# A change to a kernel

A Trainium2 kernel in raw Bass. Each change is traced through the code before it is run; then its result is given, and at the end why.

## The inputs

From the reference program:

~~~python
D_MODEL = 1024
BATCH = 1
SEQ = 256
DEPTH = 2
N_MIXERS = 2
N_CONV_LAYERS = (DEPTH + 1) // 2
N_ATTN_LAYERS = DEPTH // 2
D_FF = 2816
CONV_WIDTH = 31
DIFF_HEAD_DIM = 64
N_DIFF_HEADS = D_MODEL // (2 * DIFF_HEAD_DIM)
Q_BLOCK = 128
EPS = 1e-6
kernel_name = "hybrid_conformer_conv_diff_attn_macaron"
_drawn_inputs = setup_inputs
def setup_inputs(seed: int = 0) -> dict:
    key = jax.random.key(seed)
    ks = jax.random.split(key, 24)
    D, F, W, H, d = D_MODEL, D_FF, CONV_WIDTH, N_DIFF_HEADS, DIFF_HEAD_DIM
    NC, NA = N_CONV_LAYERS, N_ATTN_LAYERS
    nrm = lambda k, shape, s: jax.random.normal(k, shape, jnp.float32) * s
    gain = lambda k, shape: 1.0 + nrm(k, shape, 0.02)
    return {
        "x": nrm(ks[0], (BATCH, SEQ, D), 1.0),
        "ffn_norm": gain(ks[1], (DEPTH, 2, D)),
        "ffn_w_in": nrm(ks[2], (DEPTH, 2, D, 2 * F), D ** -0.5),
        "ffn_w_out": nrm(ks[3], (DEPTH, 2, F, D), F ** -0.5),
        "mix_norm": gain(ks[4], (DEPTH, D)),
        "conv_w_in": nrm(ks[5], (NC, D, 2 * D), D ** -0.5),
        "conv_b_in": nrm(ks[6], (NC, 2 * D), 0.02),
        "conv_dw": nrm(ks[7], (NC, W, D), W ** -0.5),
        "conv_dw_b": nrm(ks[8], (NC, D), 0.02),
        "conv_ln_g": gain(ks[9], (NC, D)),
        "conv_ln_b": nrm(ks[10], (NC, D), 0.02),
        "conv_w_out": nrm(ks[11], (NC, D, D), D ** -0.5),
        "conv_b_out": nrm(ks[12], (NC, D), 0.02),
        "attn_w_qkv": nrm(ks[13], (NA, D, 3 * D), D ** -0.5),
        "attn_q_norm": gain(ks[14], (NA, d)),
        "attn_k_norm": gain(ks[15], (NA, d)),
        "attn_lq1": nrm(ks[16], (NA, d), 0.1),
        "attn_lk1": nrm(ks[17], (NA, d), 0.1),
        "attn_lq2": nrm(ks[18], (NA, d), 0.1),
        "attn_lk2": nrm(ks[19], (NA, d), 0.1),
        "attn_subln_g": gain(ks[20], (NA, 2 * d)),
        "attn_w_out": nrm(ks[21], (NA, D, D), D ** -0.5),
    }
def setup_inputs(seed=0):
    import zlib
    import numpy as np
    out = dict(_drawn_inputs(seed))
    spreads = {}
    factors = {'ffn_norm': 3.373,
     'mix_norm': 2.917,
     'conv_b_in': 3.73,
     'conv_ln_g': 3.484,
     'conv_ln_b': 3.742,
     'attn_q_norm': 7.459,
     'attn_k_norm': 7.827,
     'attn_subln_g': 6.488}
    for name, (base, spread) in spreads.items():
        noise = np.random.default_rng([zlib.crc32(name.encode()), seed]).standard_normal(out[name].shape)
        drawn = base * np.exp(spread * noise) if base else spread * noise
        out[name] = __import__('jax').numpy.asarray(drawn.astype(out[name].dtype))
    for name, factor in factors.items():
        out[name] = (out[name] * factor).astype(out[name].dtype)
    return out
~~~

## The kernel

This version passes the check below. Parts that the changes do not touch are left out, as marked.

~~~python
import math
from contextlib import ExitStack
import numpy as np
import concourse.bass as bass
from concourse import mybir
ALU = mybir.AluOpType
ACT = mybir.ActivationFunctionType
F32 = mybir.dt.float32
F32R = mybir.dt.float32r
AX_X = mybir.AxisListType.X
P = 128
D = 1024
T = 256
TT = T // P
KT = D // P
F = 2816
W = 31
PAD = W - 1
# ... lines 19 to 25 left out
CH = 256
FCH = F // CH
BANK = 512
UNIT = 2048
HALF = UNIT // 2
RAW = 3
RING = 6
AHEAD = 4
PIECED = 3
# ... lines 35 to 41 stand in the diff
ROWS = W + 3
PC = 64
GROUPS = (D - VK * P) // PC
SHIFTS = 16
LAG = SHIFTS - 1
HALVES = 2 * GROUPS
HALF_COLS = SHIFTS * PC
DIAG_RING = 4
STAGES = [("ffn", 0, 0, FCH), ("conv", 0, 0, 2 * D // BANK), ("ffn", 0, 1, FCH),
# ... lines 51 to 64 left out
CONV, ATTN = 1, 4
OUT_GROUPS = [(0, 4), (4, 2), (6, 2)]
POWERS = [("turn", 0, 0), ("turn", 1, 0), ("ln", 0, 0), ("turn", 2, 0), ("turn", 3, 0), ("turn", 4, 0)] \
    + [("qk", m, t) for m in range(4) for t in range(TT)] \
    + [("out", g, t) for g in range(len(OUT_GROUPS)) for t in range(TT)] + [("turn", 5, 0)]
POWER_AT = {key: n for n, key in enumerate(POWERS)}
# ... lines 71 to 81 left out
TAPS_DONE = [DVE_TILES * W - LATE - 2, DVE_TILES * W - LATE - 1, DVE_TILES * W]
def trunk(nc, x, ffn_norm, mix_norm, conv_b_in, conv_b_out,
          attn_q_norm, attn_k_norm, attn_lq1, attn_lk1, attn_lq2, attn_lk2, attn_subln_g,
          shape_ident, x_turned, shape_dist, conv_table, conv_diags, units, out):
    with ExitStack() as ctx:
        def sb(name, shape, dt=F32):
            return ctx.enter_context(nc.sbuf_tensor(name, shape, dt))
        def sem(name):
            return ctx.enter_context(nc.semaphore(name))
# ... lines 91 to 94 left out
        xg = sb("xg", [P, TT, D])
        gain = sb("gain", [P, 2, D])
        a_hi = sb("a_hi", [P, KT, T], F32R)
        a_lo = sb("a_lo", [P, KT, T], F32R)
        h_hi = sb("h_hi", [P, 2, 2, T], F32R)
        h_lo = sb("h_lo", [P, 2, 2, T], F32R)
        hs = sb("hs", [P, 2, TT, CH])
        hid, sil = hs[:, 0, :, :], hs[:, 1, :, :]
        ident = sb("ident", [P, P])[:, :]
# ... lines 104 to 107 left out
        exponent = sb("exponent", [P, 8])
        diags = sb("diags", [P, DIAG_RING, HALF_COLS])
        mix = sb("mix", [P, MIX])
        junk = mix[:, 0:2 * BANK].rearrange("p (t n) -> p t n", t=TT)
        acc = ctx.enter_context(nc.psum_tensor("acc", [P, 4, BANK], F32))
        pg = ctx.enter_context(nc.psum_tensor("pg", [P, 2, BANK], F32))
        pt = ctx.enter_context(nc.psum_tensor("pt", [P, 2, BANK], F32))
# ... lines 115 to 121 stand in the diff
        at += GROUPS * (LAG + P)
        gain0 = mix[:, at - KT:at]
        x_and_gain = mix[:, at - KT:at + KT * T]
        cv = mix[:, at:at + KT * T].rearrange("p (k n) -> p k n", k=KT)
        at += KT * T
        cv2 = cv[:, VK:KT, :].rearrange("p k (h n) -> p (k h) n", h=2)
        table = mix[:, at:at + KT * ROWS + GROUPS]
        chan = mix[:, at:at + KT * ROWS].rearrange("p (k w) -> p k w", k=KT)
        at += KT * ROWS
        group_b = mix[:, at:at + GROUPS]
# ... lines 132 to 139 stand in the diff
        at += 6
        warm = mix[:, at:at + 1]
        at += 1
        assert at <= MIX
        b_in = xg
        hT = cv[:, 0:2, :]
        xT = cv
        at = 0
        qT = mix[:, at:at + H * T].rearrange("p (h n) -> p h n", h=H)
        at += H * T
        kT = mix[:, at:at + H * T].rearrange("p (h n) -> p h n", h=H)
        at += H * T
        vv = mix[:, at:at + TT * D].rearrange("p (t n) -> p t n", t=TT)
        at += TT * D
        spread = diags.rearrange("p r n -> p (r n)")
        aT = spread[:, 0:AT_SLOTS * T].rearrange("p (s b n) -> p s b n", s=AT_SLOTS, b=TT)
        sc = spread[:, AT_SLOTS * T:(AT_SLOTS + 2 * SC_SLOTS) * T].rearrange("p (s c n) -> p s c n", s=SC_SLOTS, c=2)
        bias = hs[:, 1, :, :]
        o_sb = gain[:, 0, :].rearrange("p (t n) -> p t n", t=TT)
        small = mix[:, at:at + 448]
        at += 448
        assert at <= MIX
# ... lines 162 to 179 left out
        hi_done = sem("hi_done")
# ... lines 181 to 194 left out
        xg_ready = sem("xg_ready")
# ... lines 196 to 204 left out
        chunk_out = sem("chunk_out")
# ... lines 206 to 216 left out
        cv_taken = sem("cv_taken")
        bin_loaded = [sem("bin_loaded0"), sem("bin_loaded1")]
        sig_done = sem("sig_done")
# ... lines 220 to 222 left out
        u_placed = sem("u_placed")
        tap_done = sem("tap_done")
        product_done = sem("product_done")
        pair_summed = sem("pair_summed")
        c_turned = sem("c_turned")
        ln_b_set = sem("ln_b_set")
        ln_done = [sem(f"ln_done{j}") for j in range(KT // 2)]
        n_turned = sem("n_turned")
# ... lines 231 to 258 left out
            return c == FCH - 1 or s == 0 and c < FIRST_CHUNKS
        def out_factors(of, g, t):
            h0, count = OUT_GROUPS[g]
            return of[:, t, h0:h0 + count]
        def out_heads(of, g):
            h0, count = OUT_GROUPS[g]
# ... lines 265 to 273 stand in the diff
            return (pg[:, 1, :], pt[:, 0, :], pt[:, 1, :])[kt // 2 - 1][:, kt % 2 * T:(kt % 2 + 1) * T]
        @block.sync
        def _(sp):
            def load(n):
                if n >= RAW:
                    sp.wait_ge(lo_done, 2 * (n - RAW + 1))
# ... lines 280 to 289 left out
            def load_xt(i):
                cols = slice(KT + XT_PIECES[i - 1] * T if i else 0, KT + XT_PIECES[i] * T)
# ... lines 292 to 303 left out
            sp.dma_start(ident, shape_ident).then_inc(ident_loaded, 16)
            for n in range(PIECED, UNITS):
# ... lines 306 to 310 left out
                if n == UNIT0[CONV] + 12:
# ... lines 312 to 320 left out
        def _(pool):
            gains = [ffn_norm[0, 0], mix_norm[0], ffn_norm[0, 1], ffn_norm[1, 0], mix_norm[1], ffn_norm[1, 1]]
            def load_gain(n):
                pool.dma_start(gain[:, n % 2, :], gains[n].partition_broadcast(P)).then_inc(gain_loaded[n % 2], 16)
            def load_diags(h):
                pool.dma_start(diags[:, h, :], conv_diags[h]).then_inc(diag_loaded[h], 16)
            def sum_pair(p):
                n = min(2, W - 2 * p) * T
                pool.wait_ge(product_done, min(2 * p + 2, W))
                if p > 1:
                    pool.wait_ge(pair_summed, p - 1)
                nc.gpsimd.tensor_tensor(pair_sum[:, 0:n], pair_sum[:, 0:n], pair_at(p)[:, 0:n], ALU.add).then_inc(pair_summed, 1)
            def set_bias(h):
                if h >= 2:
                    pool.wait_ge(mx_done, 2 * h - 2)
                nc.gpsimd.tensor_scalar(bias[:, h % 2, :], dist, -2.0 ** (-8.0 * (h + 1) / H), None, ALU.mult).then_inc(bias_set, 1)
# ... lines 337 to 340 left out
            for n, (kind, a, t) in enumerate(POWERS):
                src, dst = {"turn": lambda: (msq[:, a, :], rstd[:, a, :]), "ln": lambda: (ln_v, ln_r),
                            "qk": lambda: (grp[:, t, :], grr[:, t, :]),
                            "out": lambda: (out_factors(gro, a, t), out_factors(grro, a, t))}[kind]()
                if kind == "qk" and a == t == 0:
                    pool.wait_ge(chunk_out, 2 * OUT0[ATTN])
# ... lines 347 to 349 left out
                if kind == "turn" and a == CONV:
                    for half in range(2):
                        pool.wait_ge(turned, 4 * (CONV - 1) + 2 * half + 2)
# ... lines 353 to 357 left out
                if kind == "qk" and t == 1:
                    for h in ([2], [3], [4, 5, 6, 7], [])[a]:
                        set_bias(h)
                if kind == "turn" and a == 0:
                    pool.wait_ge(hi_done, 2 * 12)
                    load_gain(1)
                    pool.wait_ge(hi_done, 2 * 14)
                    pool.dma_start(dist[:, :], shape_dist).then_inc(dist_loaded, 16)
# ... lines 366 to 376 stand in the diff
                        pool.wait_ge(hi_done, 2 * (20 + 2 * h))
                        load_diags(h)
                if kind == "turn" and a == CONV:
                    for p in range(1, PAIRS):
                        sum_pair(p)
                    pool.wait_ge(pair_summed, PAIRS - 1)
# ... lines 383 to 388 stand in the diff
                    with nc.allow_non_contiguous_dma(reason="per-feature vectors, once"):
                        for c in range(2):
                            for b, v in enumerate((attn_q_norm, attn_k_norm)):
                                pool.dma_start(gq[c * DH:(c + 1) * DH, b:b + 1],
                                               v[0].rearrange("(d a) -> d a", a=1)).then_inc(at_loaded, 16)
                        pool.dma_start(gs, attn_subln_g[0].rearrange("(d a) -> d a", a=1)).then_inc(at_loaded, 16)
                    for b, v in enumerate((attn_lq1, attn_lk1, attn_lq2, attn_lk2)):
                        pool.dma_start(lam4[:, b, :], v[0].partition_broadcast(P)).then_inc(at_loaded, 16)
        @block.tensor
        def _(pe):
            def unit_ready(n, i=0):
                pe.wait_ge(lo_done, 2 * (n + 1) + i * 2 * RING)
            def products(dst, stat_hi, stat_lo, moves, first, last, begins, ends=None, rests=None):
                for j, (m_hi, _) in enumerate(moves):
                    mm = pe.matmul(dst[j], stat_hi, m_hi, start=first, stop=False)
                    if begins and j == 0:
                        mm.then_inc(unit_begun, 1)
                for j, (_, m_lo) in enumerate(moves):
                    pe.matmul(dst[j], stat_hi, m_lo, start=False, stop=False)
                if rests is not None:
                    pe.wait_ge(s_lo_done, rests)
                for j, (m_hi, _) in enumerate(moves):
                    mm = pe.matmul(dst[j], stat_lo, m_hi, start=False, stop=last)
                    if ends is not None:
                        mm.then_inc(ends, 1)
            def first_unit(n, part, banks, hooks={}, i=0, norm=None):
# ... lines 415 to 418 left out
                if norm is not None:
                    pieces.sort(key=lambda piece: piece[1])
                for j, (k, t) in enumerate(pieces):
                    if j in hooks:
                        hooks[j]()
                    if norm is not None and k == 0:
                        pe.wait_ge(a_lo_done, 4 * norm + 2 * part + t + 1)
# ... lines 426 to 433 left out
                    products([banks[t]], a_hi[:, kt, tok], a_lo[:, kt, tok], [(hi[:, cols], lo[:, cols])],
                             kt == 0, end, j == 0, chunk_done if end else None)
            def early_unit(n, banks):
                for k in range(4):
# ... lines 438 to 443 left out
                    pe.wait_ge(hi_done if k % 2 else even_hi_done, 2 * n + k // 2 + 1)
# ... lines 445 to 482 left out
            def turn(r, half, t):
                pe.wait_ge(xg_ready, 4 * (r - 1) + 2 * half + t + 1)
                if half:
                    pe.wait_ge(a_lo_done, 4 * r + t + 1)
                for k in range(4):
                    mm = pe.transpose(pt[:, t, k * P:(k + 1) * P], xg[:, t, half * BANK + k * P:half * BANK + (k + 1) * P], ident)
# ... lines 489 to 493 left out
            def enter(s, banks):
# ... lines 495 to 498 left out
                turn(s, 0, 1)
                first_unit(UNIT0[s], 0, banks, {5: lambda: turn(s, 1, 0), 6: lambda: turn(s, 1, 1)}, norm=s)
                first_unit(UNIT0[s] + 1, 1, banks, norm=s)
            def ffn(s):
# ... lines 503 to 505 left out
                def turn_gated(c):
                    if s == c == 0:
                        pe.wait_ge(ident_loaded, 16)
                    pe.wait_ge(chunk_out, 2 * (o0 + c + 1))
                    for k in range(2):
                        for t in range(TT):
                            mm = pe.transpose(pt[:, 0, (2 * k + t) * P:(2 * k + t + 1) * P],
                                              hid[:, t, k * P:(k + 1) * P], ident)
# ... lines 514 to 519 left out
                def chunk(c, i, first):
                    if c > 1:
                        pe.wait_ge(chunk_out, 2 * (o0 + c) + i * 4)
# ... lines 523 to 538 left out
            def conv(s):
                u, c0 = UNIT0[s], CHUNK0[s]
                chunks = STAGES[s][3]
                def turn_u(c):
                    pe.wait_ge(chunk_out, 2 * (c0 + c + 1))
                    if c >= 2:
                        pe.wait_ge(u_placed, 2 * c - 2)
                    for k in range(2):
                        for t in range(TT):
                            mm = pe.transpose(pt[:, c % 2, (2 * k + t) * P:(2 * k + t + 1) * P],
                                              hid[:, t, k * P:(k + 1) * P], ident)
                    mm.then_inc(u_turned, 1)
                for c in range(chunks):
                    banks = [(acc if c % 2 else pg)[:, t, :] for t in range(TT)]
                    if c >= 2:
                        pe.wait_ge(chunk_out, 2 * (c0 + c - 1))
                    if c == 0:
                        enter(s, banks)
# ... lines 557 to 567 stand in the diff
                            pe.wait_ge(diag_loaded_again[h % DIAG_RING], 16 * (h // DIAG_RING))
                        for i in range(SHIFTS // 2):
                            b = h % 2 * (SHIFTS // 2) + i
                            mm = pe.matmul(sums(g), diags[:, h % DIAG_RING, i * P:(i + 1) * P],
                                           up2[:, g, LAG - b:LAG - b + P], start=b == 0, stop=b == SHIFTS - 1)
                        mm.then_inc(diag_used, 1)
                def turn_group(g):
                    pe.wait_ge(cv_taken, g + 1)
                    k, half = VK + g // 2, g % 2
                    at = k % 2 * P + half * PC
                    return pe.transpose(by_parity(k // 2)[:, :, at:at + PC], cv2[:, g, :], ident)
                def turn_tile(k):
                    if k < DVE_TILES:
                        pe.wait_ge(tap_done, TAPS_DONE[k | 1 if k < 2 else k])
                    else:
                        pe.wait_ge(pair_summed, PAIRS)
                    for i in range(2):
                        mm = pe.transpose(by_parity(k // 2)[:, i, k % 2 * P:(k % 2 + 1) * P],
                                          cv[:, k, :].rearrange("p (m i) -> p i m", i=2)[:, i, :], ident)
                    return mm
                pe.wait_ge(pad_zero, 2)
                taps(0)
                taps(1)
                turn_u(chunks - 1)
                taps(2)
                taps(3)
                pe.wait_ge(u_placed, KT)
                taps(4)
                taps(5)
                for g in range(3):
                    turn_group(g)
                turn_group(3).then_inc(c_turned, 1)
# ... lines 600 to 611 stand in the diff
                        for i in range(2):
                            mm = pe.transpose(norm_turn(2 * j + k)[:, i * P:(i + 1) * P],
                                              xg[:, i, (2 * j + k) * P:(2 * j + k + 1) * P], ident)
                    mm.then_inc(n_turned, 1)
                def keep_warm(count):
                    spare = w_hi[(u + 2 * chunks) % RING]
# ... lines 618 to 627 stand in the diff
                    if w == 0:
                        hooks[2] = lambda: pe.wait_ge(act_done, 2)
                        hooks[3] = lambda: norm_back(2)
                    if w == 1:
                        hooks[1] = lambda: norm_back(3)
                    second_unit(s, u + 2 * chunks + w, a_left(w), w == 0, False, hooks, by_tile=w == 0, rests=2 * w + 1)
                pe.wait_ge(s_lo_done, KT)
                second_unit(s, u + 2 * chunks + KT // 2 - 1, a_left(KT // 2 - 1), False, True)
            def attn(s):
# ... lines 637 to 642 left out
                def turn_q(m, t):
                    pe.wait_ge(qn_done, TT * m + t + 1)
                    pt_free(t)
                    for k in range(GROUP):
                        mm = pe.transpose(pt[:, t, k * P:(k + 1) * P],
                                          xg[:, 0, t * BANK + k * P:t * BANK + (k + 1) * P], ident)
# ... lines 649 to 663 left out
                def turn_p(n):
                    pe.wait_ge(pr_done, n + 1)
                    pt_free(0)
                    for b in range(n % TT + 1):
                        mm = pe.transpose(pt[:, 0, b * P:(b + 1) * P], sc[:, n % SC_SLOTS, 0, b * P:(b + 1) * P], ident)
                    mm.then_inc(p_turned, 1)
                    reads[0]["p"] = n + 1
                def values(n):
# ... lines 672 to 675 left out
                    for b in range(t + 1):
                        mm = pe.matmul(pt[:, 1, 0:P], aT[:, n % AT_SLOTS, b, :], vv[:, b, h * P:(h + 1) * P],
# ... lines 678 to 680 left out
                def turn_o(g, t):
                    pe.wait_ge(on_done, TT * g + t + 1)
                    pt_free(t)
                    for k in range(OUT_GROUPS[g][1]):
                        mm = pe.transpose(pt[:, t, k * P:(k + 1) * P], out_heads(o_sb[:, t, :], g)[:, k * P:(k + 1) * P], ident)
# ... lines 686 to 730 left out
        def _(act):
            def round_half(n, half, i=0):
                if half == 0:
                    act.wait_ge(raw_ready[n % RAW], 16 * (n // RAW + (n % RAW >= PIECED)) + i * (16 * RING // RAW))
                    if n >= RING:
                        act.wait_ge(unit_begun, n - RING + 2 + i * RING)
                cols = slice(half * HALF, (half + 1) * HALF)
                nc.scalar.copy(w_hi[n % RING][:, cols], raw[n % RAW][:, cols]).then_inc(hi_done, 1)
# ... lines 739 to 745 left out
            def turn(r, half, t):
                act.wait_ge(turned, 4 * (r - 1) + 2 * half + t + 1)
                nc.scalar.copy(a_hi[:, 4 * half:4 * half + 4, t * P:(t + 1) * P],
                               pt[:, t, :].rearrange("p (k n) -> p k n", k=4)).then_inc(a_hi_done, 1)
# ... lines 750 to 766 left out
            def ffn(s):
                f, u, c0 = FFN0[s], UNIT0[s], CHUNK0[s]
                def gate(c, i=0):
                    for t in range(TT):
                        act.wait_ge(chunk_done, 2 * (c0 + c) + t + 1 + i * 4)
# ... lines 772 to 774 left out
                def hidden(c, i=0):
                    act.wait_ge(hid_turned, FCH * f + c + 1 + i * 2)
                    nc.scalar.copy(h_hi[:, c % 2, :, :].rearrange("p k n -> p (k n)"),
                                   pt[:, 0, :] if by_tensor(s, c) else hT.rearrange("p k n -> p (k n)")).then_inc(h_hi_done, 1)
                if s == 0:
# ... lines 780 to 784 left out
                    def quarter(n, k):
                        act.wait_ge(quarter_ready[n][k], 16)
                        cols = slice(k * BANK, (k + 1) * BANK)
                        nc.scalar.copy(w_hi[n][:, cols], raw[n][:, cols]).then_inc(hi_done if k % 2 else even_hi_done, 1)
# ... lines 789 to 796 left out
                    round_half(3, 0)
                    round_half(3, 1)
# ... lines 799 to 805 left out
                act.wait_ge(power_done, POWER_AT["turn", s, 0] + 1)
# ... lines 807 to 833 left out
            def conv(s):
                u, c0 = UNIT0[s], CHUNK0[s]
                chunks = STAGES[s][3]
                def place(c):
                    act.wait_ge(u_turned, c + 1)
                    for k in (2 * c, 2 * c + 1):
                        src = pt[:, c % 2, k % 2 * T:(k % 2 + 1) * T]
                        if k < VK:
                            mm = nc.scalar.copy(up[:, k, PAD:PAD + T], src)
                        else:
                            for half in range(2):
                                for i in range(2):
                                    mm = nc.scalar.copy(up2[i * PC:(i + 1) * PC, 2 * (k - VK) + half, LAG:LAG + P],
                                                        src[half * PC:(half + 1) * PC, :].rearrange("p (m i) -> p i m", i=2)[:, i, :])
                        mm.then_inc(u_placed, 1)
# ... lines 849 to 864 stand in the diff
                            if j == 0:
                                mm = nc.scalar.activation(dst, src, ACT.Identity, bias=chan[:, DVE_TILES, W:W + 1], scale=weight)
                            else:
                                mm = nc.scalar.activation(dst, src, ACT.Copy, scale=weight)
                            mm.then_inc(product_done, 1)
                act.wait_ge(table_loaded, 16)
                enter(s)
# ... lines 872 to 892 stand in the diff
                for i in range(2):
# ... lines 894 to 901 stand in the diff
                                             ACT.Silu, bias=chan[:, kt, W + 2:W + 3], scale=chan[:, kt, W + 1:W + 2]).then_inc(done, 1)
                for kt in range(KT):
                    silu(kt)
                for w in range(1, 4):
                    tick(u + 2 * chunks + w)
            def attn(s):
                u, c0 = UNIT0[s], CHUNK0[s]
                def take(c, t):
                    act.wait_ge(chunk_done, 2 * (c0 + c) + t + 1)
# ... lines 911 to 918 left out
                    nc.scalar.activation(xg[:, 0, t * BANK:(t + 1) * BANK], src, ACT.Copy, scale=rstd[:, s, t:t + 1])
                    nc.scalar.activation(xg[:, 1, t * BANK:(t + 1) * BANK], src, ACT.Square,
                                         scale=rstd[:, s, t:t + 1]).then_inc(qkv_out, 1)
                def place_q(m, t):
# ... lines 923 to 925 left out
                    for a, dst in enumerate((qT, kT)):
                        mm = nc.scalar.activation(dst[:, PAIR * m:PAIR * (m + 1), t * P:(t + 1) * P],
                                                  pt[:, t, a * CH:(a + 1) * CH].rearrange("p (k n) -> p k n", k=PAIR), ACT.Copy,
# ... lines 929 to 937 left out
                def place_p(n):
# ... lines 939 to 942 left out
                    nc.scalar.copy(aT[:, n % AT_SLOTS, :, :].rearrange("p b n -> p (b n)")[:, 0:keys],
                                   pt[:, 0, 0:keys]).then_inc(p_placed, 1)
                def place_o(n):
# ... lines 946 to 948 left out
                    nc.scalar.activation(o_sb[:, t, k * P:(k + 1) * P], pt[:, 1, 0:P], ACT.Copy,
                                         scale=rs[:, n % 8, 0:1]).then_inc(o_placed, 1)
                def squares(g, t):
# ... lines 952 to 955 left out
                    nc.scalar.activation(out_heads(xg[:, 1, t * BANK:(t + 1) * BANK], g), out_heads(o_sb[:, t, :], g),
                                         ACT.Square).then_inc(osq_done, 1)
                def round_o(g, t):
                    h0, count = OUT_GROUPS[g]
                    act.wait_ge(on_turned, TT * g + t + 1)
                    nc.scalar.activation(a_hi[:, h0:h0 + count, t * P:(t + 1) * P],
                                         pt[:, t, 0:count * P].rearrange("p (k n) -> p k n", k=count), ACT.Copy,
                                         scale=gs).then_inc(o_hi_done, 1)
                enter(s)
                round_half(u + 5, 0)
                act.wait_ge(power_done, POWER_AT["turn", s, 0] + 1)
# ... lines 967 to 1078 left out
        def _(dve):
# ... lines 1080 to 1086 left out
            def rest_half(n, half, i=0):
                dve.wait_ge(hi_done, 2 * n + half + 1 + i * 2 * RING)
                cols = slice(half * HALF, (half + 1) * HALF)
                nc.vector.tensor_tensor(w_lo[n % RING][:, cols], raw[n % RAW][:, cols],
                                        w_hi[n % RING][:, cols].bitcast(F32), ALU.subtract).then_inc(lo_done, 1)
# ... lines 1092 to 1098 left out
            def update(r, half, t, scale):
                cols = slice(half * BANK, (half + 1) * BANK)
                dve.wait_ge(acc_done, 4 * (r - 1) + 2 * half + t + 1)
                nc.vector.scalar_tensor_tensor(out=xs[:, t, cols], in0=acc[:, 2 * t + half, :], scalar=scale,
                                               in1=xs[:, t, cols], op0=ALU.mult, op1=ALU.add).then_inc(x_ready, 1)
            def times_gain(r, half, t):
# ... lines 1105 to 1107 left out
                nc.vector.tensor_tensor(xg[:, t, cols], xs[:, t, cols], gain[:, r % 2, cols], ALU.mult).then_inc(xg_ready, 1)
            def turn_rest(r, half, t):
                dve.wait_ge(a_hi_done, 4 * r + 2 * half + t + 1)
                dst = (slice(None), slice(4 * half, 4 * half + 4), slice(t * P, (t + 1) * P))
                nc.vector.tensor_tensor(a_lo[dst], pt[:, t, :].rearrange("p (k n) -> p k n", k=4),
                                        a_hi[dst].bitcast(F32), ALU.subtract).then_inc(a_lo_done, 1)
            def token_factors(r):
                dve.wait_ge(ss_done, 4 * (r + 1))
                link(nc.vector.tensor_tensor(msq[:, r, :], ss[:, r, :, 0], ss[:, r, :, 1], ALU.add))
                nc.vector.tensor_scalar(msq[:, r, :], msq[:, r, :], 1.0 / D, EPS, ALU.mult, ALU.add).then_inc(mean_done, 1)
            def enter(s, scale):
                if s == 0:
                    def tile(kt):
# ... lines 1121 to 1123 left out
                        nc.vector.scalar_tensor_tensor(out=a_lo[:, kt, :], in0=xT[:, kt, :], scalar=gain0[:, kt:kt + 1],
                                                       in1=a_hi[:, kt, :].bitcast(F32), op0=ALU.mult, op1=ALU.subtract)                             .then_inc(a_lo_done if kt % 2 else tile_lo_done, 1)
                    def quarter(n, k):
                        if k % 2:
                            dve.wait_ge(hi_done, 2 * n + k // 2 + 1)
# ... lines 1129 to 1131 left out
                        nc.vector.tensor_tensor(w_lo[n][:, cols], raw[n][:, cols], w_hi[n][:, cols].bitcast(F32),
                                                ALU.subtract).then_inc(lo_done if k % 2 else even_lo_done, 1)
# ... lines 1134 to 1159 left out
                rest_half(n, 1)
            def ffn(s):
                f, u, c0, o0 = FFN0[s], UNIT0[s], CHUNK0[s], OUT0[s]
                def gated(c, i=0):
                    for t in range(TT):
                        dve.wait_ge(silu_done, 2 * (FCH * f + c) + t + 1 + i * 4)
                        src = pg[:, t, CH:2 * CH] if c else acc[:, 2 * t, CH:2 * CH]
                        nc.vector.scalar_tensor_tensor(out=hid[:, t, :], in0=src,
                                                       scalar=rstd[:, s, t:t + 1], in1=sil[:, t, :],
                                                       op0=ALU.mult, op1=ALU.mult).then_inc(chunk_out, 1)
                def turn_hidden(c, i=0):
                    dve.wait_ge(chunk_out, 2 * (o0 + c + 1) + i * 4)
                    for a in range(4):
                        for b in range(4):
                            mm = nc.vector.transpose(
                                hT[b * 32:(b + 1) * 32, :, :].rearrange("p k (t n) -> p k t n", t=TT)[:, :, :, a * 32:(a + 1) * 32],
                                hid[a * 32:(a + 1) * 32, :, :].rearrange("p t (k n) -> p k t n", k=2)[:, :, :, b * 32:(b + 1) * 32])
                    mm.then_inc(hid_turned, 1)
                def hidden(c, i=0):
                    dve.wait_ge(h_hi_done, FCH * f + c + 1 + i * 2)
                    nc.vector.tensor_tensor(h_lo[:, c % 2, :, :].rearrange("p k n -> p (k n)"),
                                            pt[:, 0, :] if by_tensor(s, c) else hT.rearrange("p k n -> p (k n)"),
                                            h_hi[:, c % 2, :, :].rearrange("p k n -> p (k n)").bitcast(F32),
                                            ALU.subtract).then_inc(h_lo_done, 1)
                if s:
                    tick(u + 1)
                power_ready("turn", s, 0)
# ... lines 1187 to 1217 left out
            def conv(s):
                u, c0 = UNIT0[s], CHUNK0[s]
                chunks = STAGES[s][3]
                def glu(c):
                    src = acc if c % 2 else pg
                    dve.wait_ge(bin_loaded[c * CH // BANK], 16)
                    for t in range(TT):
                        dve.wait_ge(chunk_done, 2 * (c0 + c) + t + 1)
                        nc.vector.scalar_tensor_tensor(
                            out=ab[:, t, :].rearrange("p (g n) -> p g n", g=2),
# ... lines 1228 to 1236 stand in the diff
                    return cv[:, k, :]
                def tap(k, j):
                    if j == 0:
                        dve.wait_ge(u_placed, k + 1)
                        mm = nc.vector.tensor_scalar(cv[:, k, :], up[:, k, 0:T], chan[:, k, 0:1], chan[:, k, W:W + 1],
                                                     ALU.mult, ALU.add)
                    else:
                        dve.wait_ge(tap_done, tapped[k])
                        mm = nc.vector.scalar_tensor_tensor(out=dve_sum(k, j), in0=up[:, k, j:j + T], scalar=chan[:, k, j:j + 1],
                                                            in1=dve_sum(k, j - 1), op0=ALU.mult, op1=ALU.add)
# ... lines 1247 to 1258 left out
                power_ready("turn", s, 0)
# ... lines 1260 to 1265 left out
                both(AT_CHUNK[0], AT_CHUNK[0] + 3)
                tick(u + 4)
                both(AT_CHUNK[0] + 3, AT_CHUNK[1])
                glu(2)
                both(AT_CHUNK[1], AT_CHUNK[2])
                tick(u + 5)
                glu(3)
# ... lines 1273 to 1288 stand in the diff
                link(mm)
                nc.vector.tensor_scalar(ln_v, mv[:, :, 1], EPS, None, ALU.add).then_inc(mean_done, 1)
                power_ready("ln", 0, 0)
                nc.vector.scalar_tensor_tensor(out=ln_b, in0=mv[:, :, 0], scalar=-1.0, in1=ln_r,
                                               op0=ALU.mult, op1=ALU.mult).then_inc(ln_b_set, 1)
                def norm(j):
                    for i in range(2):
                        nc.vector.tensor_scalar(xg[:, i, j * T:(j + 1) * T], by_parity(j)[:, i, :], mv[:, i, 0:1],
                                                ln_r[:, i:i + 1], ALU.subtract, ALU.mult).then_inc(ln_done[j], 1)
                def rest(kt):
                    dve.wait_ge(s_hi_done, kt + 1)
# ... lines 1300 to 1314 stand in the diff
                link(mm)
                for w in range(3):
                    tick(u + 2 * chunks + w)
            def attn(s):
                u = UNIT0[s]
                def lambdas():
                    dve.wait_ge(at_loaded, 16 * 9)
                    link(nc.vector.tensor_scalar(gq[:, 0:1], gq[:, 0:1], DH ** -0.5, None, ALU.mult))
                    for a in range(2):
                        link(nc.vector.tensor_tensor(lprod, lam4[:, 2 * a, :], lam4[:, 2 * a + 1, :], ALU.mult))
# ... lines 1325 to 1330 left out
                def halves(a):
                    return xg[:, a, :].rearrange("p (t n) -> p t n", t=TT)
                def norm(scaled, factors, n, done):
                    g = factors.shape[-1]
                    factors = factors.rearrange("p (g a) -> p g a", a=1).to_broadcast([P, g, n])
                    scaled = scaled.rearrange("p (g d) -> p g d", d=n)
                    nc.vector.tensor_tensor(scaled, scaled, factors, ALU.mult).then_inc(done, 1)
                def mean_squares(squared, g, n, under):
                    link(nc.vector.reduce_sum(g, squared.rearrange("p (g d) -> p g d", d=n), AX_X))
                    nc.vector.tensor_scalar(g, g, under / n, under * EPS, ALU.mult, ALU.add).then_inc(mean_done, 1)
                def mean_qk(m, t):
                    dve.wait_ge(qkv_out, 2 * Q_AND_K[m] + t + 1)
                    mean_squares(halves(1)[:, t, :], grp[:, t, :], DH, 1.0)
                def norm_qk(m, t):
                    power_ready("qk", m, t)
                    norm(halves(0)[:, t, :], grr[:, t, :], DH, qn_done)
                def mean_out(g, t):
                    dve.wait_ge(osq_done, TT * g + t + 1)
                    mean_squares(out_heads(halves(1)[:, t, :], g), out_factors(gro, g, t), P, (1.0 - LAMBDA_INIT) ** -2)
                def norm_out(g, t):
                    power_ready("out", g, t)
                    norm(out_heads(o_sb[:, t, :], g), out_factors(grro, g, t), P, on_done)
# ... lines 1353 to 1364 left out
                def combined(n):
# ... lines 1366 to 1370 left out
                    link(nc.vector.tensor_scalar(f, rs[:, n % 8, 1:2], sm[:, slot, 0:1], nlam, ALU.mult, ALU.mult))
                    nc.vector.scalar_tensor_tensor(out=sc[:, slot, 0, 0:keys], in0=sc[:, slot, 1, 0:keys],
                                                   scalar=f, in1=sc[:, slot, 0, 0:keys],
                                                   op0=ALU.mult, op1=ALU.add).then_inc(pr_done, 1)
                def rest_o(g, t):
# ... lines 1376 to 1378 left out
                    nc.vector.scalar_tensor_tensor(out=a_lo[dst], in0=pt[:, t, 0:count * P].rearrange("p (k n) -> p k n", k=count),
                                                   scalar=gs, in1=a_hi[dst].bitcast(F32), op0=ALU.mult,
                                                   op1=ALU.subtract).then_inc(o_lo_done, 1)
# ... lines 1382 to 1483 left out
def weight_units(ffn_w_in, ffn_w_out, conv_w_in, conv_w_out, attn_w_qkv, attn_w_out):
    def halves(w):
# ... lines 1486 to 1492 left out
    for s, (kind, layer, which, chunks) in enumerate(STAGES):
# ... lines 1494 to 1504 left out
def conv_layouts(dw, dw_b, ln_g, ln_b):
# ... lines 1506 to 1509 left out
    taps = dw[::-1, VK * P:].reshape(W, GROUPS, PC)
# ... lines 1511 to 1533 left out
        args.append(nc.dram_tensor(name, a.shape, F32, kind="ExternalInput").ap())
# ... lines 1535 to 1537 left out
        args.append(nc.dram_tensor(name, a.shape, mybir.dt.from_np(a.dtype), kind="ExternalInput").ap())
# ... lines 1539 to 1545 left out
~~~

## The check

Each version is built for the chip and then run in the instruction-level simulator with its race detector on. The run must end, and the outputs must be finite and agree with the reference within bounds. A version can fail by a data race, a semaphore race, a deadlock, NaN or inf, wrong values, a read of memory that it has not written, or a refusal by the build. The simulator fills memory that was never written with NaN and refuses most reads of bytes that still belong to an earlier tile.

## Change 1, to the kernel above

~~~diff
--- before.py
+++ after.py
@@ -35,7 +35,7 @@
 WARM = 10
 XT_PIECES = [1, 2, 4, 8]
 FIRST_CHUNKS = 3
-MIX = 7552
+MIX = 7568
 VK = 4
 DVE_TILES = 3
 PAIRS = -(-W // 2)
@@ -115,7 +115,6 @@
         at = 0
         ab = mix[:, at:at + TT * BANK].rearrange("p (t n) -> p t n", t=TT)
         at += TT * BANK
-        sg = sil
         up = mix[:, at:at + VK * (PAD + T)].rearrange("p (k n) -> p k n", k=VK)
         at += VK * (PAD + T)
         up2 = mix[:, at:at + GROUPS * (LAG + P)].rearrange("p (g n) -> p g n", g=GROUPS)
@@ -132,8 +131,8 @@
         at += GROUPS
         b_out = mix[:, at:at + D]
         at += D
-        bn = mix[:, at:at + 48].rearrange("p (t a s) -> p t a s", t=2, a=4)
-        at += 48
+        bn = mix[:, at:at + 60].rearrange("p (t a s) -> p t a s", t=2, a=5)
+        at += 60
         mv = mix[:, at:at + 4].rearrange("p (t a) -> p t a", t=2)
         at += 4
         ln_v, ln_r, ln_b = mix[:, at:at + 2], mix[:, at + 2:at + 4], mix[:, at + 4:at + 6]
@@ -265,9 +264,11 @@
             return of[:, h0 % GROUP * P:(h0 % GROUP + count) * P]
         def by_parity(j):
             return (pg, pt)[j // 2][:, j % 2, :].rearrange("p (i n) -> p i n", i=2)
+        def gates(c, t):
+            return pt[:, c % 2, t * CH:(t + 1) * CH]
         pair_sum = sil.rearrange("p t n -> p (t n)")
         def pair_at(p):
-            return gain[:, 1, p % 2 * 2 * T:(p % 2 + 1) * 2 * T] if p else pair_sum
+            return gain[:, p // 2 % 2, p % 2 * 2 * T:(p % 2 + 1) * 2 * T] if p else pair_sum
         def norm_turn(kt):
             if kt < 2:
                 return acc[:, 2 + kt, 0:T]
@@ -366,11 +367,8 @@
                     pool.dma_start(table, conv_table).then_inc(table_loaded, 16)
                     pool.wait_ge(hi_done, 2 * 16)
                     pool.dma_start(b_out, conv_b_out[0].partition_broadcast(P)).then_inc(b_out_loaded, 16)
-                if kind == "turn" and a < 4 and a != CONV:
-                    if a:
-                        pool.wait_ge(xg_ready, 4 * a)
-                    else:
-                        pool.wait_ge(hi_done, 2 * 18)
+                if kind == "turn" and CONV < a < 4:
+                    pool.wait_ge(xg_ready, 4 * a)
                     load_gain(a + 2)
                 if kind == "turn" and a == 0:
                     for h in range(DIAG_RING):
@@ -383,6 +381,7 @@
                     nc.gpsimd.tensor_tensor(cv[:, DVE_TILES, :], pair_sum[:, 0:T], pair_sum[:, T:2 * T], ALU.add) \
                         .then_inc(pair_summed, 1)
                     pool.wait_ge(pair_summed, PAIRS)
+                    load_gain(a + 1)
                     load_gain(a + 2)
                 if kind == "turn" and a == CONV + 1:
                     pool.wait_ge(x_ready, 4 * (CONV + 1))
@@ -557,11 +556,11 @@
                     else:
                         first_unit(u + 2 * c, 0, banks, {4: lambda: turn_u(c - 1)})
                         first_unit(u + 2 * c + 1, 1, banks)
-                def taps(g):
+                def taps(g, halves=(0, 1)):
                     pe.wait_ge(u_placed, VK + g // 2 + 1)
                     if g >= 2:
                         pe.wait_ge(cv_taken, g - 1)
-                    for h in (2 * g, 2 * g + 1):
+                    for h in (2 * g + half for half in halves):
                         if h < DIAG_RING:
                             pe.wait_ge(diag_loaded[h], 16)
                         else:
@@ -600,12 +599,19 @@
                 taps(6)
                 turn_tile(0)
                 turn_tile(1).then_inc(c_turned, 1)
-                taps(7)
+                taps(7, (0,))
                 turn_tile(2)
                 turn_tile(3).then_inc(c_turned, 1)
-                for g in range(4, 7):
+                for g in range(4, 6):
                     turn_group(g)
+                turn_group(6).then_inc(c_turned, 1)
+                taps(7, (1,))
                 turn_group(7).then_inc(c_turned, 1)
+                def norm_tile(kt):
+                    pe.wait_ge(ln_done[0], 2 * kt + 2)
+                    for i in range(2):
+                        mm = pe.transpose(norm_turn(kt)[:, i * P:(i + 1) * P], xg[:, i, kt * P:(kt + 1) * P], ident)
+                    mm.then_inc(n_turned, 1)
                 def norm_back(j):
                     pe.wait_ge(ln_done[j], 2)
                     for k in range(2):
@@ -618,10 +624,10 @@
                     for _ in range(count):
                         pe.matmul(acc[:, 1, :], spare[:, 0:P], spare[:, 0:BANK], start=True, stop=True)
                 unit_ready(u + 2 * chunks)
-                keep_warm(13)
-                norm_back(0)
+                keep_warm(11)
+                norm_tile(0)
+                norm_tile(1)
                 norm_back(1)
-                keep_warm(1)
                 for w in range(KT // 2 - 1):
                     hooks = {0: lambda w=w: pe.wait_ge(s_hi_done, 2 * w + 1),
                              1 if w == 0 else 2: lambda w=w: pe.wait_ge(s_hi_done, 2 * w + 2)}
@@ -849,16 +855,16 @@
                 def sigmoids(c):
                     for t in range(TT):
                         act.wait_ge(ab_done, 2 * c + t + 1)
-                        nc.scalar.activation(sg[:, t, :], ab[:, t, CH:2 * CH], ACT.Sigmoid).then_inc(sig_done, 1)
+                        nc.scalar.activation(gates(c, t), ab[:, t, CH:2 * CH], ACT.Sigmoid).then_inc(sig_done, 1)
                 def take(g):
                     act.wait_ge(diag_used, 2 * (g + 1))
                     nc.scalar.activation(cv2[:, g, :], sums(g), ACT.Identity, bias=group_b[:, g:g + 1]).then_inc(cv_taken, 1)
                 def products(p0, p1):
                     if p0 == 0:
-                        act.wait_ge(chunk_out, 2 * (c0 + chunks))
+                        act.wait_ge(u_placed, DVE_TILES + 1)
                     for p in range(p0, p1):
-                        if p >= 3:
-                            act.wait_ge(pair_summed, p - 2)
+                        if p >= 5:
+                            act.wait_ge(pair_summed, p - 4)
                         for j in range(2 * p, min(2 * p + 2, W)):
                             dst, src = pair_at(p)[:, j % 2 * T:(j % 2 + 1) * T], up[:, DVE_TILES, j:j + T]
                             weight = chan[:, DVE_TILES, j:j + 1]
@@ -872,21 +878,24 @@
                 for c in range(chunks):
                     if c:
                         tick(u + 2 * c, 0, lambda: place(c - 1))
+                    if c == chunks - 1:
+                        products(0, 3)
                     tick(u + 2 * c + 1)
                     if c < chunks - 1:
                         sigmoids(c)
+                products(3, 5)
                 sigmoids(chunks - 1)
-                products(0, 3)
+                products(5, 7)
                 take(0)
-                products(3, 4)
+                products(7, 8)
                 take(1)
                 place(chunks - 1)
-                products(4, 6)
+                products(8, 10)
                 for g in range(2, GROUPS):
                     take(g)
-                    products(min(3 * g, PAIRS), min(3 * g + 3, PAIRS))
-                    if g in (5, 6):
-                        round_half(u + 2 * chunks + AHEAD, g - 5)
+                    products(min(3 * g + 4, PAIRS), min(3 * g + 7, PAIRS))
+                    if g in (4, 5):
+                        round_half(u + 2 * chunks + AHEAD, g - 4)
                 nc.scalar.activation(warm, chan[:, 0, 0:1], ACT.Silu)
                 act.wait_ge(power_done, POWER_AT["ln", 0, 0] + 1)
                 act.wait_ge(ln_b_set, 1)
@@ -894,8 +903,8 @@
                     nc.scalar.activation(xg[:, i, T:2 * T], by_parity(1)[:, i, :], ACT.Identity,
                                          bias=ln_b[:, i:i + 1], scale=ln_r[:, i:i + 1]).then_inc(ln_done[1], 1)
                 def silu(kt):
-                    if kt % 2 == 0:
-                        act.wait_ge(n_turned, kt // 2 + 1)
+                    if kt < 2 or kt % 2 == 0:
+                        act.wait_ge(n_turned, kt + 1 if kt < 2 else kt // 2 + 2)
                     for dst, done in ((a_hi, s_hi_done), (cv, act_done)):
                         nc.scalar.activation(dst[:, kt, :].rearrange("p (m i) -> p i m", i=2),
                                              norm_turn(kt).rearrange("p (i m) -> p i m", i=2),
@@ -1228,9 +1237,9 @@
                             in0=src[:, t, :].rearrange("p (g n) -> p g n", g=2),
                             scalar=rstd[:, s, t:t + 1], in1=b_in[:, :, c * CH:(c + 1) * CH],
                             op0=ALU.mult, op1=ALU.add).then_inc(ab_done, 1)
+                    dve.wait_ge(sig_done, 2 * c + 2)
                     for t in range(TT):
-                        dve.wait_ge(sig_done, 2 * c + t + 1)
-                        nc.vector.tensor_tensor(hid[:, t, :], ab[:, t, 0:CH], sg[:, t, :], ALU.mult).then_inc(chunk_out, 1)
+                        nc.vector.tensor_tensor(hid[:, t, :], ab[:, t, 0:CH], gates(c, t), ALU.mult).then_inc(chunk_out, 1)
                 def dve_sum(k, j):
                     if AT_CHUNK[2] - (LATE if k == 2 else 0) <= j < W - 1:
                         return pg[:, k // 2, k % 2 * T:(k % 2 + 1) * T]
@@ -1273,16 +1282,14 @@
                 both(AT_CHUNK[2], W)
                 for j in range(W - LATE, W):
                     tap(2, j)
-                    if j in (W - 5, W - 3):
-                        rest_half(u + 6 + AHEAD, (j - W + 5) // 2)
                 assert tapped[:DVE_TILES] == TAPS_DONE
-                def stats(j):
+                def stats(piece, j, c0, c1):
                     for i in range(2):
-                        mm = nc.vector.bn_stats(bn[:, i, j, :], by_parity(j)[:, i, :])
+                        mm = nc.vector.bn_stats(bn[:, i, piece, :], by_parity(j)[:, i, c0:c1])
                     return mm
-                for n, j in enumerate((2, 0, 1, 3)):
+                for n, (j, c0, c1) in enumerate(((2, 0, T), (0, 0, T), (1, 0, T), (3, 0, T - PC), (3, T - PC, T))):
                     dve.wait_ge(c_turned, n + 1)
-                    mm = stats(j)
+                    mm = stats(n, j, c0, c1)
                 link(mm)
                 for i in range(2):
                     mm = nc.vector.bn_aggr(mv[:, i, :], bn[:, i, :, :])
@@ -1300,15 +1307,18 @@
                     dve.wait_ge(act_done, kt + 1)
                     nc.vector.tensor_tensor(a_lo[:, kt, :], cv[:, kt, :], a_hi[:, kt, :].bitcast(F32),
                                             ALU.subtract).then_inc(s_lo_done, 1)
-                norm(0)
+                for kt in range(2):
+                    for i in range(2):
+                        nc.vector.tensor_scalar(xg[:, i, kt * P:(kt + 1) * P], by_parity(0)[:, i, kt * P:(kt + 1) * P],
+                                                mv[:, i, 0:1], ln_r[:, i:i + 1], ALU.subtract, ALU.mult).then_inc(ln_done[0], 1)
                 norm(2)
                 rest(0)
                 rest(1)
                 norm(3)
                 for kt in range(2, KT):
                     rest(kt)
-                    if kt < 4:
-                        rest_half(u + 7 + AHEAD, kt % 2)
+                    if kt < 6:
+                        rest_half(u + 6 + AHEAD + (kt - 2) // 2, kt % 2)
                 dve.wait_ge(b_out_loaded, 16)
                 for t in range(TT):
                     mm = nc.vector.tensor_tensor(xs[:, t, :], xs[:, t, :], b_out, ALU.add)
~~~

### Trace

1. Hunks in order.
- MIX goes from 7552 to 7568. `sg` is removed.
- `bn` grows from 48 to 60 columns (5 pieces).
- `gates(c, t)` is new, in `pt[:, c % 2]`. `pair_at` now spans both gain slots.
- Pool: gain 2 is now loaded after the pair sums of CONV, beside gain 3.
- PE: `taps(g, halves)`, with `taps(7)` split around turn_tile(2), turn_tile(3) and turn_group 4..6, plus an extra `c_turned` increment. `norm_tile` replaces `norm_back(0)`, and keep_warm counts change.
- ACT: sigmoids write PSUM. products start earlier with a wait on `u_placed`, and the pair ring is deeper. round_half moves to g 4 and 5, and silu's `n_turned` counts change.
- DVE: one wait on `sig_done` per chunk, rest_half moves, statistics come in 5 pieces, and norm(0) is split by tile.

2. Space in `mix`. 1024 + 4*286 + 8*143 = 3312; + 2048 = 5360; + 272 + 8 + 1024 = 6664; + 60 + 4 + 6 + 1 = 6735, under 7568. SBUF growth is 64 bytes per partition.

3. `gates`. ACT writes fp32 to PSUM, and DVE's `tensor_tensor(hid, ab, gates)` has one PSUM input; both are legal. Could DVE read gates(c, 0) while ACT writes gates(c, 1) in the same bank? `dve.wait_ge(sig_done, 2 * c + 2)` stands before both reads, so no. For c=0 and c=1 the banks last held the entry turns, whose DVE reads precede glu(c) in DVE's queue, and ACT waits on `ab_done`. For c=2, bank 0 held turn_u(0), which ACT itself read in place(0); DVE's taps of tiles 0 and 1 wait for that read on `u_placed` before glu(2), and ACT waits on `ab_done`. For c=3, place(1) came first, and ACT waits for `u_placed` 4 in products(0, 3) before sigmoids(3). turn_u(c) overwrites bank c%2 only after `chunk_out` 2*(c0+c+1), after both gate reads. Each use is ordered.

4. Pair ring. p=0 is `sil`; p=1 gain[0, 512:]; p=2 gain[1, 0:512]; p=3 gain[1, 512:]; p=4 gain[0, 0:512]; p=5 reuses p=1. ACT at p=5 waits for `pair_summed` 1, which is sum_pair(1). p=15 waits for 11 and reuses 11's slot. The ranges are 0-3, 3-5, 5-7, 7-8, 8-10, then g=2 gives 10-13 and g=3 gives 13-16, so all 16 pairs appear once. sum_pair(1) needs product_done 4, already issued before p=5, so there is no cycle.

5. Early products read `up[:, 3, j:j+T]`, pad columns included. `u_placed` 4 comes from place(1) with k=3. The line zeroing the pad is left out. ACT has already waited for `ab_done` 6 in sigmoids(2), and glu(2) follows DVE taps that read padded tiles; that supports an order, though the zeroing itself is unseen. `sil` is no longer the sigmoid buffer, so the old wait on `chunk_out` is not needed for it.

6. Gains. Slot 1 receives 1, 3, 5 and slot 0 receives 2, 4. `CONV < a < 4` gives loads 4 and 5, and CONV itself loads 2 and 3. The per-slot order is unchanged. The loads of 2 and 3 follow `pool.wait_ge(pair_summed, PAIRS)`, by which time every product has been written and read. Stage 0 takes its gain from `gain0`.

7. Weight ring. ACT's u+12 needs raw loaded, which needs lo_done 2*(u+10), that is unit u+9, rested by DVE tick(u+5). Moving u+10 later does not block it. DVE now rests u+10 at kt=2,3 and u+11 at kt=4,5. PE unit u+10 (w=2) waits for these; rest(3) needs silu(3), fed by norm_back(1), issued earlier. rest(5) needs norm_back(2), a hook of w=0. ACT's u+13 comes after all silus and needs u+10. No cycle arises.

8. norm_tile. DVE increments ln_done[0] to 2 after kt=0 and to 4 after kt=1; the waits are 2 and 4. `n_turned` is 1, 2, then 3, 4, 5 from norm_back 1, 2, 3. silu waits 1, 2, then kt=2: 3, kt=4: 4, kt=6: 5. norm_turn(0) and norm_turn(1) are acc banks 2 and 3, so ACT reading bank 2 while PE writes bank 3 touches separate banks.

9. Split `taps(7)`. h=14 starts the sum at b=0 and h=15 ends it at b=15. Between them PE transposes go to `pg` bank 1 and `pt` bank 1. The definition of `sums` is left out; the four by_parity regions fill all of pg and pt, which points to acc, so the open accumulation keeps its bits. take(7) waits for diag_used 16, given before turn_group(7). No deadlock.

10. Statistics. Increments of `c_turned`: group 3 gives 1, tile 1 gives 2, tile 3 gives 3, group 6 gives 4, group 7 gives 5. Groups 4, 5, 6 have at = 0, 64, 128 and group 7 has at = 192, so piece 3 reads columns 0:192 and piece 4 reads 192:256. The written bytes match. The pieces are of unequal length (256, 256, 256, 192, 64); how bn_aggr weighs them the Trainium skill does not say.

11. Are the two accesses around `c_turned` 4 kept apart by bank? After `turn_group(6).then_inc(c_turned, 1)` DVE may run `bn_stats(..., by_parity(3)[:, i, 0:192])`, a read of `pt` bank 1 on all partitions. PE goes on to `taps(7, (1,))` and `turn_group(7)`, which writes `by_parity(3)` columns 192:256 for i=0 and 1: `pt` bank 1 again, all quadrants. turn_group(7) waits only for `cv_taken` 8, from ACT take(7), which waits for `diag_used` 16, from PE. No DVE semaphore is in that chain. DVE's read waits for 4, not 5. The bytes are disjoint but the bank is shared. The Trainium skill's PSUM page says a TensorE write and a VectorE read on one bank and quadrant collide even at disjoint columns, and must be guarded by bank.

12. Is the overlap reachable in time? DVE reaches piece 3 after six 256-column statistics following its last tap. PE meanwhile does turn_tile(2), turn_tile(3), three groups, eight matmuls and a round trip through ACT. Both spans are of the order of a few microseconds, so overlap is plausible but not certain. The old code had turn_group(7) finished before the only statistics of that bank. The passing wait `TAPS_DONE[k | 1 if k < 2 else k]` likewise holds turn_tile(0) until its bank neighbour, tile 1, is summed.

13. Weighing. Rings, counts, weights and gains close. The one unordered pair is DVE's bn_stats piece 3 against PE's turn_group(7) in `pt` bank 1. The forecast is a PSUM bank conflict reported as a data race; the remaining chance of a pass rests on the detector looking only at bytes or at actual overlap.

Verdict before the run: it fails with a data race (chance of passing: 35 in 100).

### Result

The version failed with a data race.

~~~text
PsumBankConflict: PSUM bank conflict (core 0): PE WRITE(pt) and the earlier DVE READ(pt) both use PSUM bank 7, partitions 0-31, and nothing orders them: the earlier instruction is DVE instruction #379 and engine PE is only synchronized with DVE instructions through #371.
Prior Instruction I-6179 : DVE BNStats out=[dt.float32@mix_set+6712:[[7568, 128], [1, 6]]] in=[dt.float32@pt_set+768:[[1024, 128], [1, 192]]] 
Current Instruction I-1653 :  PE Matmult wait:S[cv_taken]>=8 out=[dt.float32@pt_set+704:[[1024, 128], [256, 2], [1, 64]]] in=[dt.float32@ident_set:[[128, 128], [1, 128]], dt.float32@mix_set+5232:[[7568, 128], [1, 128]]] start_tensor_calc=True stop_tensor_calc=True is_transpose=True tile_size=(128, 128) tile_position=(0, 0)  update:S[c_turned]++1
~~~

## Trying a fix

Step 11 found it: the Matmult waiting `cv_taken>=8` is `turn_group(7)`, writing from `pt_set+704`; DVE #379, reading `pt_set+768`, is piece 3 for `i=1`. PE knows DVE only through #371. A repair must carry that read's completion to PE; waiting for `c_turned` 5 would undo the split.

~~~diff
--- before.py
+++ after.py
@@ -215,4 +215,5 @@
         diag_used = sem("diag_used")
         cv_taken = sem("cv_taken")
+        piece_read = sem("piece_read")
         bin_loaded = [sem("bin_loaded0"), sem("bin_loaded1")]
         sig_done = sem("sig_done")
@@ -607,4 +608,5 @@
                 turn_group(6).then_inc(c_turned, 1)
                 taps(7, (1,))
+                pe.wait_ge(piece_read, 1)
                 turn_group(7).then_inc(c_turned, 1)
                 def norm_tile(kt):
@@ -1291,4 +1293,6 @@
                     dve.wait_ge(c_turned, n + 1)
                     mm = stats(n, j, c0, c1)
+                    if n == 3:
+                        mm.then_inc(piece_read, 1)
                 link(mm)
                 for i in range(2):
~~~

The second `bn_stats` of piece 3 now releases `turn_group(7)`, so both reads of `pt` bank 1 precede that write. DVE needs only `c_turned` 4, given by `turn_group(6)` before PE waits, and `taps(7, (1,))` still feeds `take(7)`; no cycle closes. The semaphore has one increment and one wait. What remains is the weighing of unequal pieces by `bn_aggr`, or a later fault in the norm or weight-ring code that this conflict hid. Chance of passing: 84 in 100.

The patched version passed the check.

The run confirms that ordering `turn_group(7)` after the piece 3 read removes the conflict, and that five unequal pieces stay within the bounds; the patched version was not run on a chip. It cures the fault and gives up the unsafe overlap of that read with that write. Making DVE wait for `c_turned` 5 before piece 3 would also order them, but would lose the early read.

## Why change 1 failed

The PSUM page of the Trainium skill decides it: two engines must be kept apart per bank and quadrant, not per byte. Before the change, the statistics of that bank waited for `turn_group(7)`, the last of the four group transposes into it; the change let those of piece 3 start after `turn_group(6)`.

On a chip (not run) the skill page gives `PSUM_COLLISION` and mostly wrong read data whenever the two overlap in time. Nothing excludes that overlap, though it need not occur in every run.

The trace in hindsight. The forecast was right, and step 11, which holds, decided it. The message fits step 12: synchronization through DVE #371 is likely the last tap of tile 2, after which six statistics and two of piece 3 reach #379. It settles the doubt in step 13, since the checker goes by bank and by missing order, not by bytes. Step 5 rested on the unseen pad zeroing, step 9 on the left-out body of `sums`, and step 12 on guessed durations. Step 10's doubt about `bn_aggr` is settled for this check: the patched version keeps the five unequal pieces and passes.

To carry over. When a wait for a whole PSUM bank is split so that one engine may use the finished columns early, check that every access by another engine to that bank and quadrant is ordered before or after that use, even when the columns are disjoint.
